# A change to a kernel

A Trainium2 kernel in raw Bass. Each change is traced through the code before it is run; then its result is given, and at the end why.

## The inputs

From the reference program:

~~~python
D_MODEL = 1024
BATCH = 1
SEQ = 128
DEPTH = 1
DEC_BATCH = 1
DEC_SEQ = 1024
PAST_LEN = 128
GRID_W = 64
MLA_HEADS = 8
QK_NOPE = 64
QK_ROPE = 32
V_DIM = 64
Q_LORA = 384
KV_LORA = 256
ROPE_BASE = 10000.0
Q_BLOCK = 128
HG_HEADS = 4
HG_DK = 128
HG_DV = 128
HG_WIDTH = HG_HEADS * HG_DV
HG_CHUNK = 16
D_FF = 2816
CONV_W = 3
EPS = 1e-6
IN_SPLITS = [Q_LORA, KV_LORA, QK_ROPE,
             HG_HEADS * HG_DK,
             HG_HEADS * HG_DK,
             HG_HEADS * HG_DK,
             HG_WIDTH,
             HG_WIDTH,
             D_MODEL,
             D_MODEL]
D_IN = sum(IN_SPLITS)
kernel_name = 'mla_hgrn2_convglu_prefix_diffusion_step'
_drawn_inputs = setup_inputs
def setup_inputs(seed: int = 0) -> dict:
    key = jax.random.key(seed)
    ks = iter(jax.random.split(key, 40))
    def nrm(shape, scale):
        return jax.random.normal(next(ks), shape, jnp.float32) * scale
    def gain(shape):
        return 1.0 + nrm(shape, 0.02)
    D = D_MODEL
    return {
        'x_prompt': nrm((BATCH, SEQ, D), 1.0),
        'x_sample': nrm((DEC_BATCH, DEC_SEQ, D), 1.0),
        'cache_ckv': nrm((DEC_BATCH, DEPTH, PAST_LEN, KV_LORA), 1.0),
        'cache_krope': nrm((DEC_BATCH, DEPTH, PAST_LEN, QK_ROPE), 1.0),
        'state_hgrn_fwd': nrm((DEC_BATCH, DEPTH, HG_HEADS, HG_DK, HG_DV), 0.3),
        'state_hgrn_bwd': nrm((DEC_BATCH, DEPTH, HG_HEADS, HG_DK, HG_DV), 0.3),
        'c': nrm((DEC_BATCH, D), 1.0),
        'c_ctx': nrm((D,), 1.0),
        'w_mod': nrm((DEPTH, D, 6 * D), D ** -0.5),
        'b_mod': nrm((DEPTH, 6 * D), 0.01),
        'g_mix': gain((DEPTH, D)),
        'w_in': nrm((DEPTH, D, D_IN), D ** -0.5),
        'g_q': gain((DEPTH, Q_LORA)),
        'w_uq': nrm((DEPTH, Q_LORA, MLA_HEADS * (QK_NOPE + QK_ROPE)), Q_LORA ** -0.5),
        'g_kv': gain((DEPTH, KV_LORA)),
        'w_ukv': nrm((DEPTH, KV_LORA, MLA_HEADS * (QK_NOPE + V_DIM)), KV_LORA ** -0.5),
        'w_mla_o': nrm((DEPTH, MLA_HEADS * V_DIM, D), (MLA_HEADS * V_DIM) ** -0.5),
        'lb_param': nrm((DEPTH + 1, 2, HG_HEADS * HG_DK), 0.5),
        'g_hg': gain((DEPTH, HG_WIDTH)),
        'w_hg_o': nrm((DEPTH, HG_WIDTH, D), HG_WIDTH ** -0.5),
        'w_out': nrm((DEPTH, D, D), D ** -0.5),
        'g_ffn': gain((DEPTH, D)),
        'w_ffn_in': nrm((DEPTH, D, 2 * D_FF), D ** -0.5),
        'conv_w': nrm((DEPTH, CONV_W, D_FF), CONV_W ** -0.5),
        'conv_b': nrm((DEPTH, D_FF), 0.01),
        'w_ffn_out': nrm((DEPTH, D_FF, D), D_FF ** -0.5),
        'g_final': gain((D,)),
    }
def setup_inputs(seed=0):
    import zlib
    import numpy as np
    out = dict(_drawn_inputs(seed))
    spreads = {}
    factors = {'cache_ckv': 8.0,
     'cache_krope': 8.0,
     'state_hgrn_fwd': 49.656,
     'state_hgrn_bwd': 49.599,
     'b_mod': 3.693,
     'g_mix': 3.286,
     'g_q': 8.0,
     'g_kv': 8.585,
     'g_hg': 8.0,
     'g_ffn': 4.082,
     'conv_b': 36.405,
     'g_final': 7.73}
    for name, (base, spread) in spreads.items():
        noise = np.random.default_rng([zlib.crc32(name.encode()), seed]).standard_normal(out[name].shape)
        drawn = base * np.exp(spread * noise) if base else spread * noise
        out[name] = jnp.asarray(drawn.astype(out[name].dtype))
    for name, factor in factors.items():
        out[name] = (out[name] * factor).astype(out[name].dtype)
    return out
~~~

## The kernel

This version passes the check below. Parts that the changes do not touch are left out, as marked.

~~~python
import numpy as np
import concourse.bass as bass
from concourse import mybir
from contextlib import ExitStack
F32 = mybir.dt.float32
F32R = mybir.dt.float32r
I32 = mybir.dt.int32
ACT = mybir.ActivationFunctionType
ALU = mybir.AluOpType
AX = mybir.AxisListType
P = 128
D = 1024
KD = D // P
TL, TC = 1024, 128
NT = TL + TC
TILES = NT // P
# ... lines 17 to 31 left out
ROWS_A = (("b_mod", 48), ("g_mix", 8), ("g_ffn", 8), ("g_final", 8), ("conv_b", 22), ("g_q", 3),
# ... lines 33 to 35 left out
    at, out = 0, {}
# ... lines 37 to 40 left out
AT_A, NA = starts(ROWS_A)
# ... lines 42 to 44 left out
        self.nc, self.at = nc, offset
# ... lines 46 to 62 left out
class WeightStream:
    def __init__(self, nc, arena, sems, tag):
# ... lines 65 to 70 left out
        self.lo_ready = sems("w_lo_ready")
        self.used = sems("w_used")
    def load(self, sp, c, s, pairs, free=True):
        if free:
            sp.wait_ge(self.lo_ready, c - 1)
# ... lines 76 to 84 left out
    def split_lo(self, pool, s, c, free=True, size=KD * P):
        pool.wait_ge(self.hi_ready, c + 1)
        flat = [t[s][:, :, :].rearrange("p k n -> p (k n)")[:, 0:size] for t in (self.lo, self.raw, self.hi)]
        pool.tensor_tensor(flat[0], flat[1], flat[2], ALU.subtract).then_inc(self.lo_ready, 1)
def gemm_chunk(pe, psum, w_hi, w_lo, x_hi, x_lo, kts, before=None):
    last = None
# ... lines 91 to 100 left out
class Norm:
    def __init__(self, arena, sems, tag, cst, kts, width, rb=None):
        self.cst, self.kts, self.width = cst, kts, width
# ... lines 104 to 118 left out
    def dve_add(self, dve, k):
        dve.wait_ge(self.sq_ready, k + 1)
        if k == 1:
            dve.tensor_tensor(self.acc[:, :], self.sq[0][:, :], self.sq[1][:, :], ALU.add).then_inc(self.acc_ready, 1)
        if k >= 2:
            dve.wait_ge(self.acc_ready, k - 1)
            dve.tensor_tensor(self.acc[:, :], self.acc[:, :], self.sq[k % 2][:, :], ALU.add).then_inc(self.acc_ready, 1)
# ... lines 126 to 130 left out
    def act_std(self, act, psum):
        act.wait_ge(self.sums_ready, 1)
        act.activation(self.stat[:, 0:TILES], psum[:, 0:TILES], ACT.Sqrt, scale=1.0 / self.width,
                       bias=self.cst.eps[:, 0:1]).then_inc(self.std_ready, 1)
# ... lines 135 to 149 left out
        self.ident = arena("ident", [P, P])
        self.ones = arena("ones", [P, P])
        self.eps = arena("eps", [P, 8])
        self.cols_a = arena("cols_a", [P, NA])
        self.cols_b = arena("cols_b", [P, NB])
        self.mod = arena("mod", [P, 48, 2])
        self.gain_mix = arena("gain_mix", [P, KD, 2])
# ... lines 157 to 163 left out
def make_gain(dve, cst, dst, sc, g, done):
    dve.tensor_scalar(dst[:, :, :], cst.mod[:, sc:sc + KD, :], 1.0, None, ALU.add).then_inc(done, 1)
    dve.wait_ge(done, 1)
    dve.tensor_tensor(dst[:, :, :], dst[:, :, :], cst.cols_a[:, AT_A[g]:AT_A[g] + KD].unsqueeze(2).to_broadcast([P, KD, 2]),
                      ALU.mult).then_inc(done, 1)
# ... lines 169 to 231 left out
FREED = freed_counts()
def schedule():
    at = {s: [] for s in range(SLOTS)}
# ... lines 235 to 278 left out
def sibling_view(t, first, n, b):
    base = t[:, 0, first:first + n]
    return bass.AP(base.tensor, base.offset, [base.ap[0], [2 * b, n // (2 * b)], [NT + b, 2], [1, b]])
def halves(t, plane, g, b):
    v = t[:, plane, g * CH:(g + 1) * CH].rearrange("p (n h b) -> p n h b", h=2, b=b)
    return v[:, :, 0, :], v[:, :, 1, :]
def block_totals(t, plane, g, b):
# ... lines 286 to 292 stand in the diff
        w = WeightStream(nc, Arena(nc, base + 2 * KD * NT * 4), sems, "s2")
        first = Arena(nc, base)
# ... lines 295 to 308 stand in the diff
        y = [last(f"a1_y{i}", [P, NT]) for i in range(2)]
        early = Arena(nc, upper)
        tot = [early("tot0", [P, 2, NT])]
        q, kd = early("hg_q", [P, NT]), early("hg_kd", [P, NT])
        qd, kk = early("hg_qd", [P, 2, NT]), early("hg_kk", [P, 2, NT])
        v_raw, gate0 = early("v_raw", [P, NT]), early("hg_gate0", [P, NT])
        early_end = early.at
        k_level = [early(f"k_level{i}", [P, NT]) for i in range(2)]
        v_tok, scores = early("v_tok", [P, TILES, P]), early("hg_scores", [P, TILES, P])
        state = early("hg_state", [P, 2, 8, P])
        gate = [gate0, early("hg_gate1", [P, NT])]
        tot += [early(f"tot{n}", [P, 2, NT >> n]) for n in range(1, LEVELS + 1)]
        w_mod_end = early.at
        ctx_state = early("ctx_state", [P, 2, P])
        masks = early("masks", [P, LEVELS + 1, P], I32)
# ... lines 324 to 329 stand in the diff
        w2_hi = Arena(nc, early_end - NT * 4)("w_chunk2_hi", [P, KD, P], F32R)
        w2_lo = over("w_chunk2_lo", [P, KD, P], F32R)
# ... lines 332 to 342 left out
        psum = ctx.enter_context(nc.psum_tensor("s2_psum", [P, 8, 512], F32))
        b_ps, by_act, by_dve, sig_done = sems("bank_product"), sems("evicted_act"), sems("evicted_dve"), sems("sigmoid_done")
        g_stored = [sems(f"gate_stored{i}") for i in range(SIG_RING)]
        rot_ready = sems("rot_ready")
        sel_step, wm_loaded = sems("sel_step"), [sems(f"wm_loaded{i}") for i in range(2)]
# ... lines 348 to 354 stand in the diff
        mod_ps, mod_row, modt_ps, mod_ready, gain_done = (sems("mod_product"), sems("mod_row_ready"), sems("mod_transposed"),
                                                          sems("mod_ready"), sems("gain_done"))
# ... lines 357 to 385 left out
        def freed(engine, s):
            by, count = FREED[s]
            engine.wait_ge({"dve": by_dve, "act": by_act, "sigmoid": sig_done}[by], count)
        def columns(c):
# ... lines 390 to 392 left out
            if kind == "kv":
                return C_PKV + n * P
# ... lines 395 to 400 stand in the diff
            @block.sync
            def _(sp):
# ... lines 403 to 409 left out
                def load_mod(n):
                    if n >= 2:
                        sp.wait_ge(mod_ps, n - 1)
                    sp.dma_start(w_mod[n % 2][:, :, :], io["w_mod"][:, (4 + n) * 512:(5 + n) * 512]
# ... lines 414 to 421 left out
                def item(kind, h):
# ... lines 423 to 439 left out
                    if kind == "up_load":
                        sp.wait_ge(q_split_done, 1)
# ... lines 442 to 464 stand in the diff
                    c, j = divmod(s, NCH)
                    if j == 0 and 2 < c + 2 < TOTAL:
                        load(c + 2)
                    for kind, h, lv in SCHEDULE[s]:
                        if kind == "mod" and h + 2 < MODS:
                            load_mod(h + 2)
                        if kind == "L" and lv != 1:
                            continue
# ... lines 473 to 475 left out
                    if s == HG_FIRST + 3:
                        sp.wait_ge(mod_ready, 1)
                        for n, (at, g) in enumerate(((2 * KD, 0), (2 * KD, 1), (5 * KD, 0), (5 * KD, 1))):
                            sp.dma_start(io["rows"][n:n + 1, :].rearrange("a (k p) -> p (a k)", p=P),
                                         cst.mod[:, at:at + KD, g], allow_slow_non_contiguous=True).then_inc(rows_out, 16)
# ... lines 481 to 490 left out
                for i in range(SIG_RING):
                    sp.wait_ge(g_stored[i], 16 * sum(slot_kind(s) == "g" and SIG_USE[s][0] % SIG_RING == i for s in SIG_USE))
# ... lines 493 to 497 left out
            def _(pe):
                def product(s, k, n):
                    c, j = divmod(s, NCH)
# ... lines 501 to 503 left out
                def vectors():
                    pe.wait_ge(consts_loaded, 48)
                    pe.transpose(psum[:, 7, 0:NA], rows_a[0:NA, :], cst.ident[0:NA, 0:NA])
                    pe.transpose(psum[:, 7, P:P + NB], rows_b[0:NB, :], cst.ident[0:NB, 0:NB]).then_inc(vec_t, 1)
                def x_tile(t):
                    pe.wait_ge(xs_ready, t + 1)
# ... lines 510 to 552 stand in the diff
                    freed(pe, s - NCH if c > 2 else s - 2 * NCH)
                    for k in range(KD):
                        for n in range(3):
                            last = product(s, k, n)
                    last.then_inc(b_ps, 1)
                def mod_product(n):
# ... lines 559 to 561 left out
                    for i in range(2):
                        for quad in range(4):
                            k = 4 * i + quad
                            last = pe.matmul(psum[32 * quad:32 * quad + 32, 6 + n % 2, :], cc[:, k, :], w_mod[n % 2][:, k, :],
# ... lines 566 to 576 left out
                def item(kind, h, lv):
# ... lines 578 to 676 left out
                    if kind == "cache":
# ... lines 678 to 682 left out
                        pe.transpose(psum[:, 3, 384:384 + ROPE], pkr[r, TL:NT], cst.ident[r, r]).then_inc(cache_t, 1)
# ... lines 684 to 687 left out
                    if kind == "ckv_out":
# ... lines 689 to 691 left out
                        for k in range(2):
                            last = pe.transpose(psum[:, 3, k * P:(k + 1) * P], pqkv[:, 3 + k, TL:NT], cst.ident[:, :])
# ... lines 694 to 696 left out
                    if kind == "q_rb":
                        pe.wait_ge(norm_kv.rb_ready, 1)
                        norm_q.pe_broadcast(pe, psum[:, 5:8, :])
# ... lines 700 to 715 stand in the diff
                    for kind, h, lv in SCHEDULE[s]:
                        item(kind, h, lv)
            @block.scalar
            def _(act):
# ... lines 720 to 726 stand in the diff
                    if c > 2:
                        act.wait_ge(b_ps, 3 * (c - 1))
                    if CHUNKS[c][0] == "kr":
                        act.wait_ge(w.loaded[s], 16 * (c // 2 + 1))
                        act.activation(w.raw[s][:, :, 96:112], w.raw[s][:, :, 80:96], ACT.Copy, scale=-1.0)
                        act.activation(w.raw[s][:, :, 112:128], w.raw[s][:, :, 64:80], ACT.Copy).then_inc(rot_ready, 1)
                        act.wait_ge(rot_ready, 1)
                    w.split_hi(act, s, 16 * (c // 2 + 1), c, False)
                def evict(s):
                    c, j = divmod(s, NCH)
# ... lines 737 to 758 left out
                def item(kind, h, lv):
# ... lines 760 to 792 left out
                    if kind == "S":
                        act.wait_ge(s_ps, h + 1)
                        act.activation(ostat[:, 0:TILES], psum[:, S_BANK, 0:TILES], ACT.Sqrt, scale=1.0 / DK,
                                       bias=cst.eps[:, 0:1]).then_inc(std_ready, 1)
# ... lines 797 to 831 left out
                    if kind == "up_split":
                        act.wait_ge(up_loaded, 16)
                        up.split_hi(act).then_inc(up_hi_ready, 1)
# ... lines 835 to 848 stand in the diff
                    act.wait_ge(h_y, k + 1)
                    act.activation(h_hi[:, k, :], y[k % 2][:, :], ACT.Copy).then_inc(h_hi_ready, 1)
                act.wait_ge(vec_cols, 1)
                act.activation(silu_c[:, :, :].rearrange("p g k -> p (g k)"), cst.cols_b[:, AT_B["c"]:NB],
                               ACT.Silu).then_inc(silu_ready, 1)
# ... lines 854 to 873 stand in the diff
                    for kind, h, lv in SCHEDULE[s]:
                        item(kind, h, lv)
                    if s % NCH == NCH - 1 and 2 < s // NCH + 2 < TOTAL:
                        split(s // NCH + 2)
            @block.gpsimd
            def _(pool):
                def item(kind, h, lv):
                    if kind == "D":
# ... lines 882 to 884 left out
                        pool.tensor_tensor(kd[:, :], kk[:, 0, :], kk[:, 1, :], ALU.add).then_inc(kd_ready, 1)
                    if kind == "K":
# ... lines 887 to 896 left out
                        pool.tensor_tensor(tot[lv][:, :, :], v[:, :, :, 0], v[:, :, :, 1], ALU.mult).then_inc(tot_ready, 1)
                        for g in range(3):
# ... lines 899 to 906 left out
                            pool.tensor_tensor(upper, upper, of_lower, ALU.mult).then_inc(k_upd, 1)
# ... lines 908 to 926 left out
                for t in range(TILES):
                    pool.dma_start(x_rows[t][:, :], io["x"](t)).then_inc(x_loaded[t], 16)
                    if t == 0:
                        pool.memset(cst.ones[:, :], 1.0)
                        pool.memset(cst.eps[:, :], EPS).then_inc(ones_set, 1)
                        pool.memset(cc[:, :, :], 0.0).then_inc(cc_clear, 1)
# ... lines 933 to 935 left out
                pool.tensor_tensor(w2_lo[:, :, :], w.raw[0][:, :, :], w2_hi[:, :, :], ALU.subtract).then_inc(w.lo_ready, 1)
# ... lines 937 to 943 left out
            def _(dve):
                def evict(s):
# ... lines 946 to 948 left out
                    if kind == "q":
# ... lines 950 to 953 left out
                        dve.tensor_tensor(q[:, cols], bank(j), sigt[u % SIG_RING][:, :], ALU.mult).then_inc(by_dve, 1)
                    elif kind == "o":
# ... lines 956 to 961 left out
                        dve.scalar_tensor_tensor(gate[h % 2][:, cols], bank(j), cst.a("g_hg", h), sigt[u % SIG_RING][:, :],
                                                 ALU.mult, ALU.mult).then_inc(by_dve, 1)
# ... lines 964 to 972 left out
                def item(kind, h, lv):
                    if kind == "F":
                        if h > 0:
                            dve.wait_ge(k_upd, UPD * h)
                            dve.wait_ge(kt_ps, 6 * h)
                        dve.wait_ge(by_act, FREED[NCH * CHUNKS.index(("b", h)) + NCH - 1][1])
                        for d in range(2):
                            x = 4 * d + h
                            dve.tensor_scalar(tot[0][:, d, :], tot[0][:, d, :], cst.lb1[:, x:x + 1], cst.lb[:, x:x + 1],
                                              ALU.mult, ALU.add).then_inc(f_step, 1)
                        dve.wait_ge(f_step, 3 * h + 2)
                        dve.tensor_scalar(kk[:, :, :], tot[0][:, :, :], -1.0, 1.0, ALU.mult, ALU.add).then_inc(f_step, 1)
                    if kind == "Q":
# ... lines 986 to 989 left out
                        dve.tensor_tensor(qd[:, 0, :], q[:, :], tot[0][:, 1, :], ALU.mult)
                        dve.tensor_tensor(qd[:, 1, :], q[:, :], tot[0][:, 0, :], ALU.mult).then_inc(in_ready, 1)
                        dve.wait_ge(in_ready, h + 1)
                    if kind == "L":
# ... lines 994 to 998 left out
                        for g in range(3):
# ... lines 1000 to 1013 left out
                            dve.tensor_tensor(upper, upper, of_lower, ALU.mult).then_inc(q_upd, 1)
                            dve.copy_predicated(scores[:, 3 * g:3 * g + 3, :],
                                                masks[:, lv:lv + 1, :].to_broadcast([P, 3, P]), taken).then_inc(a_done, 1)
                    if kind == "U":
                        dve.wait_ge(state_loaded, 32 * h + 32)
                        dve.wait_ge(tot_ready, LEVELS * h + LEVELS)
                        for n in range(14):
# ... lines 1021 to 1026 left out
                            dve.scalar_tensor_tensor(state[:, d, dst, :], state[:, d, src, :], tot[LEVELS][:, d, src:src + 1],
                                                     psum[:, u_bank(v), x * P:(x + 1) * P], ALU.mult, ALU.add).then_inc(s_step, 1)
# ... lines 1029 to 1034 left out
                    if kind == "O":
                        for g in range(3):
# ... lines 1037 to 1040 left out
                            dve.tensor_tensor(gate[h % 2][:, cols], bank(o_bank(g)), gate[h % 2][:, cols],
                                              ALU.mult).then_inc(gated_ready, 1)
# ... lines 1043 to 1057 left out
                    if kind == "cache":
# ... lines 1059 to 1064 left out
                        dve.tensor_tensor(pkr[r, :], pkr[r, :], rope[r, :], ALU.mult).then_inc(rot_part, 1)
                        dve.wait_ge(rot_part, 1)
                        dve.tensor_tensor(key[r, 0:TL], key[r, 0:TL], pkr[r, 0:TL], ALU.add)
                        dve.tensor_tensor(key[r, KEY_CTX:NK], key[r, KEY_CTX:NK], pkr[r, TL:NT], ALU.add).then_inc(key_ready, 1)
                    if kind in ("kv_apply", "q_apply"):
                        norm, first, done, name = (norm_kv, 3, 0, "g_kv") if kind == "kv_apply" else (norm_q, 0, 2, "g_q")
                        dve.wait_ge(norm.rb_ready, 1)
                        for k in range(norm.kts):
                            y = pqkv[:, first + k, :]
                            dve.tensor_tensor(y, y, norm.rb[:, :], ALU.mult).then_inc(scaled, 1)
                            dve.wait_ge(scaled, done + k + 1)
                            dve.tensor_scalar(y, y, cst.a(name, k), None, ALU.mult).then_inc(y_ready, 1)
# ... lines 1077 to 1090 left out
                def bounds_start():
                    dve.tensor_tensor(lbt[:, 0:8], lb0, lb1, ALU.max).then_inc(vec_cols, 1)
                    dve.wait_ge(vec_cols, 2)
                    dve.tensor_tensor(lbt[:, 8:16], lb0, lbt[:, 0:8], ALU.subtract)
                    dve.tensor_tensor(lbt[:, 16:24], lb1, lbt[:, 0:8], ALU.subtract).then_inc(lb_step, 1)
                def bounds_end():
                    dve.wait_ge(lb_exp, 1)
                    dve.tensor_tensor(lbt[:, 0:8], lbt[:, 8:16], lbt[:, 16:24], ALU.add).then_inc(lb_step, 1)
                    dve.wait_ge(lb_step, 2)
                    dve.reciprocal(lbt[:, 0:8], lbt[:, 0:8]).then_inc(lb_step, 1)
                    dve.wait_ge(lb_step, 3)
                    dve.tensor_tensor(cst.lb[:, :], lbt[:, 8:16], lbt[:, 0:8], ALU.mult).then_inc(lb_step, 1)
                    dve.wait_ge(lb_step, 4)
                    dve.tensor_scalar(cst.lb1[:, :], cst.lb[:, :], -1.0, 1.0, ALU.mult, ALU.add).then_inc(lb_step, 1)
                def x_scale(t):
# ... lines 1106 to 1134 stand in the diff
                    for g, (a, b) in enumerate(GROUPS):
                        last = dve.tensor_scalar(y[k % 2][:, a:b], x_t[:, k, a:b], cst.gain_mix[:, k, g:g + 1],
                                                 cst.mod[:, k, g:g + 1], ALU.mult, ALU.add)
                    last.then_inc(h_y, 1)
                def split_h(k):
                    dve.wait_ge(h_hi_ready, k + 1)
                    dve.tensor_tensor(h_lo[:, k, :], y[k % 2][:, :], h_hi[:, k, :], ALU.subtract).then_inc(h_lo_ready, 1)
                dve.wait_ge(vec_t, 1)
                dve.tensor_copy(cst.cols_a[:, :], psum[:, 7, 0:NA])
                dve.tensor_copy(cst.cols_b[:, :], psum[:, 7, P:P + NB]).then_inc(vec_cols, 1)
                dve.wait_ge(vec_cols, 1)
                bounds_start()
                dve.tensor_tensor(sel[:, 0:2], cst.ident[:, 0:2], cst.ident[:, 32:34], ALU.add)
                dve.tensor_tensor(sel[:, 2:4], cst.ident[:, 64:66], cst.ident[:, 96:98], ALU.add).then_inc(sel_step, 1)
                dve.wait_ge(sel_step, 1)
                dve.tensor_tensor(sel[:, 0:2], sel[:, 0:2], sel[:, 2:4], ALU.add).then_inc(sel_step, 1)
                for t in range(TILES):
# ... lines 1152 to 1170 stand in the diff
                        if kind == "mod_t" and h == MODS - 1:
                            dve.wait_ge(modt_ps, MODS)
                            dve.tensor_tensor(cst.mod[:, 2 * KD:6 * KD, :], psum[:, 5, 0:8 * MODS].rearrange("p (j g) -> p j g", g=2),
                                              cst.cols_a[:, 2 * KD:6 * KD].unsqueeze(2).to_broadcast([P, 4 * KD, 2]),
                                              ALU.add).then_inc(mod_ready, 1)
# ... lines 1176 to 1214 left out
class HeadTops:
    def __init__(self, sems, low, cst, q_hi, tops, maxima, mx_hi, mx_lo, banks, order):
        self.low, self.cst, self.banks = low, cst, banks
        self.q_hi, self.tops, self.maxima, self.mx_hi, self.mx_lo = q_hi, tops, maxima, mx_hi, mx_lo
        self.order = order
        self.at = {item: n for n, item in enumerate(order)}
# ... lines 1221 to 1241 left out
    def dve(self, dve, h, kind, u):
# ... lines 1243 to 1259 left out
        if kind == "T":
            dve.wait_ge(self.mx_hi_ready, h + 1)
            dve.scalar_tensor_tensor(self.mx_lo[0:TILES, :], ps[0:TILES, 0:P], -1.0, self.mx_hi[0:TILES, :],
                                     ALU.mult, ALU.subtract).then_inc(self.mx_lo_ready, 1)
# ... lines 1264 to 1271 left out
class UpWeights:
# ... lines 1273 to 1278 left out
    def part(self, x):
# ... lines 1280 to 1307 left out
        last = Arena(nc, end)
# ... lines 1309 to 1315 left out
def stage_attention(nc, io, cst, lower, more, low, up, home):
    with ExitStack() as ctx:
        sems = Signals(nc, ctx, "s4")
# ... lines 1319 to 1341 left out
        part = b_only("q_part", [P, NT])
# ... lines 1343 to 1414 left out
        with nc.Block() as block:
# ... lines 1416 to 1589 left out
            def _(act):
# ... lines 1591 to 1598 left out
                def split_uq_rot(part):
                    lo = uq_lo[:, :, :].rearrange("p k (h n) -> p k h n", n=P)[:, :, UQ_PARTS[part], :]
                    act.wait_ge(uq_lo_ready, part + 1)
# ... lines 1602 to 1687 left out
            def _(dve):
                r = slice(64, 96)
                def unit(kind, x, u):
# ... lines 1691 to 1702 left out
                    if kind == "q":
# ... lines 1704 to 1708 left out
                        dve.tensor_tensor(qst[x % 2][r, a:z], ring(n)[r, 0:z - a], low.rope[r, a:z], ALU.mult).then_inc(rope_part, 1)
                        dve.tensor_tensor(part[r, a:z], ring(n)[96:128, 0:z - a], low.rope[96:128, a:z], ALU.mult).then_inc(u_dve, 1)
# ... lines 1711 to 1725 left out
            def _(pool):
                r = slice(64, 96)
                def split_uq_lo(part):
# ... lines 1729 to 1731 left out
                    for k in range(3):
                        pool.wait_ge(uq_hi_ready, 3 * part + k + 1)
                        last = pool.tensor_tensor(lo[:, k, :, :], raw[:, k, :, :], hi[:, k, :, :], ALU.subtract)
                    last.then_inc(uq_lo_ready, 1)
                def unit(kind, x, u):
                    n = B_AT[kind, x, u]
                    a, z = cut(kind, u)
                    if kind == "q":
# ... lines 1740 to 1745 left out
                        pool.tensor_tensor(qst[x % 2][r, a:z], qst[x % 2][r, a:z], part[r, a:z], ALU.add).then_inc(q_roped, 1)
# ... lines 1747 to 1768 left out
def stage_merge(nc, io, cst, home, m_hi, m_lo, partial):
    with ExitStack() as ctx:
        sems = Signals(nc, ctx, "s6")
# ... lines 1772 to 1775 left out
        psum = [ctx.enter_context(nc.psum_tensor(f"s6_psum{i}", [P, 4, 512], F32)) for i in range(2)]
# ... lines 1777 to 1781 left out
        gated, y_ready, hi_ready, lo_ready = sems("gated"), sems("y_ready"), sems("hi_ready"), sems("lo_ready")
# ... lines 1783 to 1785 left out
        with nc.Block() as block:
            @block.sync
            def _(sp):
# ... lines 1789 to 1798 left out
                def load_x(k):
                    if k >= KB + 2:
                        sp.wait_ge(x_lo_ready, k - KB - 1)
                    for half in range(2):
# ... lines 1803 to 1807 left out
                        sp.dma_start(den[k % 2][to, :], io["rden"][h:h + 1, :].to_broadcast([VD, NT])).then_inc(den_loaded[k % 2], 16)
# ... lines 1809 to 1860 left out
            def _(pool):
# ... lines 1862 to 1865 left out
                def split_y(n):
                    pool.wait_ge(hi_ready, n + 1)
                    pool.tensor_tensor(m_lo[:, n, :], y[n % 2][:, :], m_hi[:, n, :], ALU.subtract).then_inc(lo_ready, 1)
# ... lines 1869 to 1894 left out
            def _(dve):
# ... lines 1896 to 1898 left out
                def normalize(n):
                    dve.wait_ge(den_loaded[n % 2], 32 * (n // 2 + 1))
                    dve.wait_ge(x_loaded[n % 2], 32 * (n // 2 + 1))
                    dve.tensor_tensor(rows[n % 2][:, :], rows[n % 2][:, :], den[n % 2][:, :], ALU.mult).then_inc(quotient, 1)
# ... lines 1903 to 1905 left out
                def gate_chunk(c):
# ... lines 1907 to 1909 left out
                    if half == 1 and n >= 2:
                        dve.wait_ge(lo_ready, n - 1)
                    for j in range(NCH):
# ... lines 1913 to 1915 left out
                        dve.tensor_tensor(dst, psum[c % 2][:, j, 0:CH], gates[c % 2][:, cols], ALU.mult).then_inc(gated, 1)
                    if half == 1:
                        dve.wait_ge(gated, 3 * c + 3)
                        dve.tensor_tensor(y[n % 2][:, :], y[n % 2][:, :], partial[:, n, :], ALU.add).then_inc(y_ready, 1)
# ... lines 1920 to 1946 left out
def stage_out_ffn(nc, io, cst, base, m_hi, m_lo, h_hi, h_lo, home):
    with ExitStack() as ctx:
        sems = Signals(nc, ctx, "s8")
        after_h = base + 2 * KD * NT * 4
        first = Arena(nc, after_h)
# ... lines 1952 to 1961 left out
        w = WeightStream(nc, first, sems, "s8")
# ... lines 1963 to 1999 left out
        sq_done, std_done, rstd_done, xs_ready = sems("sq_done"), sems("std_done"), sems("rstd_done"), sems("xs_ready")
# ... lines 2001 to 2018 left out
        with nc.Block() as block:
            @block.sync
            def _(sp):
# ... lines 2022 to 2046 left out
                for g in range(2):
                    sp.dma_start(gt1[g][:, :], io["rows"][g:g + 1, :].to_broadcast([P, D])).then_inc(rows_in, 16)
# ... lines 2049 to 2372 left out
            def _(dve):
# ... lines 2374 to 2393 left out
                def affine(t):
                    g = group(t)
                    for half in range(2):
                        dve.wait_ge(t_ps, 2 * t + half + 1)
                        if t >= 2:
                            dve.wait_ge(h_lo_ready, t - 1)
                        for k in range(4):
                            f = 4 * half + k
                            last = dve.tensor_scalar(y[t % 2][:, f, :], ps[6 + half][:, k * P:(k + 1) * P],
                                                     cst.gain_ffn[:, f, g:g + 1], cst.mod[:, 3 * KD + f, g:g + 1], ALU.mult, ALU.add)
                        last.then_inc(y_ready, 1)
# ... lines 2405 to 2489 left out
    cst = Constants(persistent)
    base = persistent.at
    half = 2 * KD * NT * 4
# ... lines 2493 to 2510 left out
def constants():
    ident = np.eye(P, dtype=np.float32)
# ... lines 2513 to 2557 left out
    io = {}
    for name, a in arrays.items():
        io[name] = nc.dram_tensor(f"in_{name}", a.shape, mybir.dt.from_np(a.dtype), kind="ExternalInput").ap()
    for name, shape in OUTPUTS:
        flat = (int(np.prod(shape[:-1])), shape[-1])
        io[name] = nc.dram_tensor(f"out_{name}", flat, F32, kind="ExternalOutput").ap()
    for name, rows, cols in (("gates", GATE_CHUNKS * P, NT), ("o_mla", HEADS * P, NT), ("o_hg", HH * DK, NT),
                             ("x1", NT, D), ("rows", 4, D), ("q", HEADS * QH, NT), ("mx", 2 * HEADS, NT), ("rden", HEADS, NT)):
        io[name] = nc.dram_tensor(f"scratch_{name}", (rows, cols), F32, kind=SCRATCH).ap()
    for name, rows, cols in (("k_hi", HEADS * VD, NK), ("k_lo", HEADS * VD, NK), ("v_hi", HEADS * P, 10 * VD), ("v_lo", HEADS * P, 10 * VD)):
        io[name] = nc.dram_tensor(f"scratch_{name}", (rows, cols), F32, kind=SCRATCH).ap()
# ... lines 2569 to 2579 left out
~~~

## The check

Each version is built for the chip and then run in the instruction-level simulator with its race detector on. The run must end, and the outputs must be finite and agree with the reference within bounds. A version can fail by a data race, a semaphore race, a deadlock, NaN or inf, wrong values, a read of memory that it has not written, or a refusal by the build. The simulator fills memory that was never written with NaN and refuses most reads of bytes that still belong to an earlier tile.

## Change 1, to the kernel above

~~~diff
--- before.py
+++ after.py
@@ -286,7 +286,13 @@
     n = CH // (2 * b)
     v = t[:, plane, 2 * n * g:2 * n * (g + 1)].rearrange("p (n h) -> p n h", h=2)
     return [v[:, :, h].unsqueeze(2).to_broadcast([P, n, b]) for h in range(2)]
-HALF_MOD = KD // 2
+QUARTERS = 4
+QW = D // QUARTERS
+QK = KD // QUARTERS
+TAKEN_BY_ACT = (5, 11, 17)
+def takes(n):
+    act = sum(x <= n for x in TAKEN_BY_ACT)
+    return ("act", act) if n in TAKEN_BY_ACT else ("dve", n + 1 - act)
 def stage_project(nc, io, cst, base, upper, h_hi, h_lo, low, up):
     with ExitStack() as ctx:
         sems = Signals(nc, ctx, "s2")
@@ -295,14 +301,15 @@
         x_rows = [first(f"x_rows{t}", [P, D]) for t in range(TILES)]
         assert first.at <= base + KD * NT * 4
         first = Arena(nc, base + KD * NT * 4)
-        piece_a = [first(f"w_mod_a{i}", [P, 4, D]) for i in range(2)]
+        piece_a = [first(f"w_mod_a{i}", [P, KD, 2 * QW]) for i in range(2)]
         rows_a, rows_b = first("rows_a", [P, P]), first("rows_b", [P, P])
-        silu_c, lbt, rstat = first("silu_c", [P, 2, KD]), first("lbt", [P, 24]), first("x_stat", [P, 3, TILES])
+        silu_c, rstat = first("silu_c", [P, 2, KD]), first("x_stat", [P, 3, TILES])
+        scaling = [first(f"x_scaling{i}", [P, P]) for i in range(3)]
         assert first.at <= base + 2 * KD * NT * 4
         first = Arena(nc, upper)
         x_t = first("x_t", [P, KD, NT])
-        pieces = piece_a + [first(f"w_mod_b{i}", [P, 4, D]) for i in range(2)]
-        m_rows = [first(f"m_rows{i}", [P, 2, 512]) for i in range(2)]
+        pieces = piece_a + [first(f"w_mod_b{i}", [P, KD, 2 * QW]) for i in range(2)]
+        m_rows = [first(f"m_rows{i}", [P, 2, QW]) for i in range(2)]
         first_end = first.at
         last = Arena(nc, low.sig_at - 2 * NT * 4 - KD * 32 * 4)
         cc = last("cc", [P, KD, 32])
@@ -324,6 +331,7 @@
         mod_rows = [early(f"mod_rows{i}", [P, 512]) for i in range(2)]
         sel = early("mod_sel", [P, 8])
         ostat = early("ostat", [P, 2 * TILES])
+        lbt = early("lbt", [P, 24])
         assert early.at <= low.sig_at - 2 * NT * 4 - KD * 32 * 4
         over = Arena(nc, early_end)
         w_mod = [over(f"s2_w_mod{i}", [P, KD, 512]) for i in range(2)]
@@ -348,7 +356,8 @@
         consts_loaded, ones_set, vec_t, vec_cols = sems("consts_loaded"), sems("ones_set"), sems("vec_transposed"), sems("vec_columns")
         cc_clear, silu_ready, cc_ready, lb_exp, lb_step = sems("cc_clear"), sems("silu_ready"), sems("cc_ready"), sems("lb_exp"), sems("lb_step")
         x_loaded, sq_done, x_std, x_rstd = [sems(f"x_loaded{t}") for t in range(TILES)], sems("x_sq"), sems("x_std"), sems("x_rstd")
-        xs_ready, xt_ps, xt_ready = sems("x_scaled"), sems("x_transposed"), sems("x_t_ready")
+        xs_ready, xt_ps = sems("x_scaling_ready"), sems("x_transposed")
+        xt_dve, xt_act = sems("x_t_by_dve"), sems("x_t_by_act")
         p_loaded, p_ps, p_rows = [sems(f"piece_loaded{i}") for i in range(4)], sems("piece_product"), sems("piece_rows")
         p_t, p_mod, p_gain = sems("piece_columns"), sems("piece_mod"), sems("piece_gain")
         h_y, h_hi_ready, h_lo_ready = sems("h_y"), sems("h_hi_ready"), sems("h_lo_ready")
@@ -395,6 +404,12 @@
             if kind == "pq":
                 return C_PQ + n * P
             return C_HG + (dict(H_STREAMS)[kind] * HH + n) * P
+        def x_taken(engine, n):
+            by, count = takes(n)
+            engine.wait_ge(xt_act if by == "act" else xt_dve, count)
+        def x_t_done(engine):
+            engine.wait_ge(xt_dve, 2 * TILES - len(TAKEN_BY_ACT))
+            engine.wait_ge(xt_act, len(TAKEN_BY_ACT))
         def places(k, dst):
             return [(dst[:, k, 0:TL], 0, TL), (dst[:, k, KEY_CTX:NK], TL, NT)]
         with nc.Block() as block:
@@ -442,23 +457,21 @@
                         sp.wait_ge(ckv_out_t, 1)
                         sp.dma_start(up.raw[:, :, :], io["w_ukv"].rearrange("(k p) n -> p k n", p=P)).then_inc(up_loaded, 16)
                 def load_piece(i):
-                    half, part = divmod(i, 2)
-                    k = io["w_mod"].rearrange("(k p) n -> p k n", p=P)[:, 4 * part:4 * part + 4, :]
+                    k = io["w_mod"].rearrange("(k p) n -> p k n", p=P)
                     for x in range(2):
-                        at = x * D + half * 512
-                        sp.dma_start(pieces[i][:, :, x * 512:(x + 1) * 512], k[:, :, at:at + 512]).then_inc(p_loaded[i], 16)
+                        at = x * D + i * QW
+                        sp.dma_start(pieces[i][:, :, x * QW:(x + 1) * QW], k[:, :, at:at + QW]).then_inc(p_loaded[i], 16)
                 for dst, name, n in ((cst.ident, "ident", P), (rows_a, "rows_a", NA), (rows_b, "rows_b", NB)):
                     sp.dma_start(dst[0:n, :], io[name]).then_inc(consts_loaded, 16)
                 load_piece(0)
-                load_piece(1)
                 load(0)
                 load(1)
-                load_piece(2)
-                load_piece(3)
+                for i in range(1, QUARTERS):
+                    load_piece(i)
                 load(2)
                 sp.dma_start(masks[:, :, :], io["masks"]).then_inc(masks_loaded, 16)
-                sp.wait_ge(p_ps, 4)
-                sp.wait_ge(p_t, 2)
+                sp.wait_ge(p_ps, QUARTERS)
+                sp.wait_ge(p_t, QUARTERS)
                 load_mod(0)
                 load_mod(1)
                 for s in range(SLOTS):
@@ -510,43 +523,50 @@
                     for half in range(2):
                         n = 2 * t + half
                         if n >= 6:
-                            pe.wait_ge(xt_ready, n - 5)
+                            x_taken(pe, n - 6)
                         for x in range(4):
                             f = 4 * half + x
-                            last = pe.transpose(psum[:, n % 6, x * P:(x + 1) * P], x_rows[t][:, f * P:(f + 1) * P], cst.ident[:, :])
+                            last = pe.matmul(psum[:, n % 6, x * P:(x + 1) * P], x_rows[t][:, f * P:(f + 1) * P],
+                                             scaling[t % 3][:, :], start=True, stop=True)
                         last.then_inc(xt_ps, 1)
                 def piece_product(i):
-                    half, part = divmod(i, 2)
                     pe.wait_ge(p_loaded[i], 32)
                     if i == 0:
                         pe.wait_ge(cc_ready, 1)
-                    if i == 2:
-                        pe.wait_ge(p_mod, 1)
+                    else:
+                        pe.wait_ge(p_rows, i)
+                    for part in range(2):
+                        for quad in range(4):
+                            k = 4 * part + quad
+                            last = pe.matmul(psum[32 * quad:32 * quad + 32, 6, :], cc[:, k, :], pieces[i][:, k, :],
+                                             start=(part == 0), stop=(part == 1))
+                    last.then_inc(p_ps, 1)
+                def piece_columns(i):
+                    pe.wait_ge(p_rows, i + 1)
+                    pe.wait_ge(sel_step, 2)
+                    pe.wait_ge(vec_cols, 1)
+                    if i > 0:
+                        pe.wait_ge(p_mod, i)
                     for x in range(2):
-                        for quad in range(4):
-                            last = pe.matmul(psum[32 * quad:32 * quad + 32, 6 + x, :], cc[:, 4 * part + quad, :],
-                                             pieces[i][:, quad, x * 512:(x + 1) * 512], start=(part == 0), stop=(part == 1))
-                    last.then_inc(p_ps, 1)
-                def piece_columns(half):
-                    pe.wait_ge(p_rows, half + 1)
-                    pe.wait_ge(sel_step, 2)
-                    for x in range(2):
-                        for j in range(4):
-                            a = 8 * x + 2 * j
-                            last = pe.matmul(psum[:, 6, a:a + 2], m_rows[half][:, x, j * P:(j + 1) * P], sel[:, 0:2],
+                        for j in range(QK):
+                            a = 4 * x + 2 * j
+                            last = pe.matmul(psum[:, 7, a:a + 2], m_rows[i % 2][:, x, j * P:(j + 1) * P], sel[:, 0:2],
                                              start=True, stop=True)
                     last.then_inc(p_t, 1)
                 def first_chunks(k):
                     if k == 0:
-                        pe.wait_ge(w.lo_ready, 2)
-                        pe.wait_ge(xt_ready, 2 * TILES)
+                        x_t_done(pe)
                     pe.wait_ge(h_lo_ready, k + 1)
                     for c in range(2):
+                        if k == 0:
+                            pe.wait_ge(w.lo_ready, c + 1)
                         for n in range(3):
                             for j in range(NCH):
                                 last = product(NCH * c + j, k, n)
                                 if k == KD - 1 and n == 2:
                                     last.then_inc(b_ps, 1)
+                        if c == 0 and k + 1 < QUARTERS:
+                            piece_columns(k + 1)
                 def bank_product(s):
                     c, j = divmod(s, NCH)
                     pe.wait_ge(w.lo_ready, c + 1)
@@ -700,16 +720,14 @@
                 vectors()
                 for t in range(TILES):
                     x_tile(t)
-                    if t == 5:
+                    if t == TILES - 3:
                         piece_product(0)
-                piece_product(1)
-                piece_columns(0)
+                    if t == TILES - 2:
+                        piece_columns(0)
                 for k in range(KD):
+                    if k + 1 < QUARTERS:
+                        piece_product(k + 1)
                     first_chunks(k)
-                    if k < 2:
-                        piece_product(2 + k)
-                    if k == 2:
-                        piece_columns(1)
                 for s in range(SLOTS):
                     if s >= 2 * NCH:
                         bank_product(s)
@@ -720,7 +738,7 @@
                 def split(c):
                     s = c % 2
                     if c == 2:
-                        act.wait_ge(p_ps, 4)
+                        act.wait_ge(p_ps, QUARTERS)
                         act.wait_ge(w.loaded[0], 32)
                         act.activation(w2_hi[:, :, :], w.raw[0][:, :, :], ACT.Copy).then_inc(w.hi_ready, 1)
                         return
@@ -835,14 +853,19 @@
                 def x_square(t):
                     act.wait_ge(x_loaded[t], 16)
                     act.activation(y[0][:, 0:D], x_rows[t][:, :], ACT.Square, accum_out=rstat[:, 0, t:t + 1]).then_inc(sq_done, 1)
-                    if t == 0:
-                        act.wait_ge(ones_set, 1)
                     act.wait_ge(sq_done, t + 1)
                     act.activation(rstat[:, 1, t:t + 1], rstat[:, 0, t:t + 1], ACT.Sqrt, scale=1.0 / D,
                                    bias=cst.eps[:, 0:1]).then_inc(x_std, 1)
-                def take_piece(half):
-                    act.wait_ge(p_ps, 2 * half + 2)
-                    act.activation(m_rows[half][:, :, :], psum[:, 6:8, :], ACT.Copy).then_inc(p_rows, 1)
+                def x_take(n):
+                    act.wait_ge(xt_ps, n + 1)
+                    t, half = divmod(n, 2)
+                    act.activation(x_t[:, 4 * half:4 * half + 4, t * P:(t + 1) * P],
+                                   psum[:, n % 6, :].rearrange("p (k n) -> p k n", k=4), ACT.Copy).then_inc(xt_act, 1)
+                def take_piece(i):
+                    act.wait_ge(p_ps, i + 1)
+                    if i >= 2:
+                        act.wait_ge(p_t, i - 1)
+                    act.activation(m_rows[i % 2][:, :, :], psum[:, 6, :].rearrange("p (x n) -> p x n", x=2), ACT.Copy).then_inc(p_rows, 1)
                 def split_h(k):
                     if k == 0:
                         act.wait_ge(xt_ps, 2 * TILES)
@@ -854,20 +877,27 @@
                 act.wait_ge(silu_ready, 1)
                 act.wait_ge(cc_clear, 1)
                 act.activation(cc[:, :, 0:2], silu_c[:, :, :].rearrange("p g k -> p k g"), ACT.Copy).then_inc(cc_ready, 1)
+                act.wait_ge(ones_set, 1)
+                act.activation(m_rows[1][0:1, 0, 0:8], cst.eps[0:1, :], ACT.Sqrt)
+                for t in range(TILES):
+                    x_square(t)
+                    if t == TILES - 2:
+                        take_piece(0)
+                    if 2 * t - 3 in TAKEN_BY_ACT:
+                        x_take(2 * t - 3)
+                split(0)
+                x_take(2 * TILES - 1)
+                split(1)
+                for k in range(KD):
+                    split_h(k)
+                    if k < 2:
+                        take_piece(k + 1)
+                    if k == 3:
+                        take_piece(3)
+                    if k == 5:
+                        split(2)
                 act.wait_ge(lb_step, 1)
                 act.activation(lbt[:, 8:24], lbt[:, 8:24], ACT.Exp).then_inc(lb_exp, 1)
-                for t in range(TILES):
-                    x_square(t)
-                split(0)
-                take_piece(0)
-                split(1)
-                for k in range(3):
-                    split_h(k)
-                take_piece(1)
-                for k in range(3, KD):
-                    split_h(k)
-                    if k == 4:
-                        split(2)
                 act.activation(sigt[0][0:1, 0:8], cst.eps[0:1, :], ACT.Sigmoid)
                 for s in range(SLOTS):
                     evict(s)
@@ -1106,29 +1136,31 @@
                     dve.wait_ge(x_std, t + 1)
                     dve.reciprocal(rstat[:, 2, t:t + 1], rstat[:, 1, t:t + 1]).then_inc(x_rstd, 1)
                     dve.wait_ge(x_rstd, t + 1)
-                    dve.tensor_scalar(x_rows[t][:, :], x_rows[t][:, :], rstat[:, 2, t:t + 1], None, ALU.mult).then_inc(xs_ready, 1)
+                    if t >= 3:
+                        dve.wait_ge(xt_ps, 2 * (t - 2))
+                    dve.tensor_scalar(scaling[t % 3][:, :], cst.ident[:, :], rstat[:, 2, t:t + 1], None, ALU.mult).then_inc(xs_ready, 1)
                 def x_take(t):
-                    for half in range(2):
-                        n = 2 * t + half
+                    for n in (2 * t, 2 * t + 1):
+                        if n in TAKEN_BY_ACT:
+                            continue
+                        half = n % 2
                         dve.wait_ge(xt_ps, n + 1)
                         dve.tensor_copy(x_t[:, 4 * half:4 * half + 4, t * P:(t + 1) * P],
-                                        psum[:, n % 6, :].rearrange("p (k n) -> p k n", k=4)).then_inc(xt_ready, 1)
-                def mod_half(half):
-                    dve.wait_ge(p_t, half + 1)
-                    a = HALF_MOD * half
+                                        psum[:, n % 6, :].rearrange("p (k n) -> p k n", k=4)).then_inc(xt_dve, 1)
+                def mod_quarter(i):
+                    dve.wait_ge(p_t, i + 1)
+                    a = QK * i
                     for x in range(2):
                         f = KD * x + a
-                        last = dve.tensor_tensor(cst.mod[:, f:f + HALF_MOD, :],
-                                                 psum[:, 6, 8 * x:8 * x + 8].rearrange("p (j g) -> p j g", g=2),
-                                                 cst.cols_a[:, f:f + HALF_MOD].unsqueeze(2).to_broadcast([P, HALF_MOD, 2]), ALU.add)
+                        last = dve.tensor_tensor(cst.mod[:, f:f + QK, :],
+                                                 psum[:, 7, 4 * x:4 * x + 4].rearrange("p (j g) -> p j g", g=2),
+                                                 cst.cols_a[:, f:f + QK].unsqueeze(2).to_broadcast([P, QK, 2]), ALU.add)
                     last.then_inc(p_mod, 1)
-                    dve.wait_ge(p_mod, half + 1)
-                    gain, g = cst.gain_mix[:, a:a + HALF_MOD, :], AT_A["g_mix"] + a
-                    dve.tensor_scalar(gain, cst.mod[:, KD + a:KD + a + HALF_MOD, :], 1.0, None, ALU.add).then_inc(p_gain, 1)
-                    dve.wait_ge(p_gain, 2 * half + 1)
-                    dve.tensor_tensor(gain, gain, cst.cols_a[:, g:g + HALF_MOD].unsqueeze(2).to_broadcast([P, HALF_MOD, 2]),
-                                      ALU.mult).then_inc(p_gain, 1)
-                    dve.wait_ge(p_gain, 2 * half + 2)
+                    dve.wait_ge(p_mod, i + 1)
+                    gain, g = cst.gain_mix[:, a:a + QK, :], cst.cols_a[:, AT_A["g_mix"] + a:AT_A["g_mix"] + a + QK]
+                    dve.scalar_tensor_tensor(gain, cst.mod[:, KD + a:KD + a + QK, :], 1.0,
+                                             g.unsqueeze(2).to_broadcast([P, QK, 2]), ALU.add, ALU.mult).then_inc(p_gain, 1)
+                    dve.wait_ge(p_gain, i + 1)
                 def affine(k):
                     if k >= 2:
                         dve.wait_ge(h_lo_ready, k - 1)
@@ -1152,19 +1184,17 @@
                     x_scale(t)
                     if t >= 1:
                         x_take(t - 1)
+                mod_quarter(0)
                 x_take(TILES - 1)
+                x_t_done(dve)
+                for i in range(QUARTERS):
+                    if i:
+                        mod_quarter(i)
+                    affine(QK * i)
+                    affine(QK * i + 1)
+                    split_h(QK * i)
+                    split_h(QK * i + 1)
                 bounds_end()
-                dve.wait_ge(xt_ready, 2 * TILES)
-                mod_half(0)
-                for half in range(2):
-                    if half:
-                        mod_half(1)
-                    first = HALF_MOD * half
-                    affine(first)
-                    for k in range(first, first + HALF_MOD):
-                        if k + 1 < first + HALF_MOD:
-                            affine(k + 1)
-                        split_h(k)
                 for s in range(SLOTS):
                     evict(s)
                     for kind, h, lv in SCHEDULE[s]:
~~~

### Trace

1. Hunks in order.
 - `HALF_MOD` gives way to `QUARTERS=4`, `QW=256`, `QK=2`, `TAKEN_BY_ACT=(5,11,17)` and `takes`.
 - Buffers: pieces become `[P, 8, 512]`, `m_rows` becomes `[P, 2, 256]`, `scaling` ×3 is new, and `lbt` moves to `early`.
 - Semaphores: `xt_ready` splits into `xt_dve` and `xt_act`; helpers `x_taken` and `x_t_done` are added.
 - Sync: quarter loads, in a new order; waits `p_ps` 4 and `p_t` 4.
 - PE: x tiles become matmuls with a diagonal; products use bank 6, columns use bank 7, and both are interleaved with the first chunks.
 - ACT: a Sqrt warm-up, `x_take`, four `take_piece`, and a later Exp.
 - DVE: diagonal scaling, 15 takes, `mod_quarter`, and a later `bounds_end`.

2. Space near h_lo. Does the second `first` arena fit in 36864 B? Pieces take 2×16384=32768, rows 1024, silu 64, stat 108 and scaling 1536. The sum is 35500 plus little padding, so it fits.

3. Upper region, in bytes from `upper`. x_t takes 0..36864, pieces 2 and 3 take 36864..69632, and `m_rows` ends at 73728. `early` has `early_end` at 46080. k_level, v_tok, scores, state and gate1 bring it to 77312. The tot levels, ctx_state, masks, mod_rows, sel and ostat follow, and `lbt` comes after all of them. So `lbt` lies above `first_end` and shares nothing with x_t or the pieces. It grows by 96 B under a printed assert whose limit depends on `low.sig_at`, which is not printed; the growth is small.

4. Overlays written later. `w2_hi` is at 41472..45568, inside piece 2, and its writer waits `act.wait_ge(p_ps, QUARTERS)`. `w_mod` is at 46080..78848, over pieces 2 and 3 and `m_rows`. Sync waits `p_ps` 4 and `p_t` 4, so the last reads of both are done. `w2_lo` starts at 78848, beyond `m_rows`.

5. If h_lo occupies the arena from `base + KD * NT * 4` (its definition is left out), h_lo[k] covers 4608k onward. k=0..2 lie in piece 0, and k=3 (13824..18432) reaches piece 1 at 16384. Is piece 1 still being read? The DVE enters `mod_quarter(1)` first, which waits `p_t` 2. That follows `p_rows` 2, which follows `p_ps` 2. Piece 1 is finished. h_lo[7] starts at 32256 and covers rows, silu, stat and scaling; all were consumed before `xt_ps` 18. `lbt` is no longer there, which matters because `bounds_end` now runs last. h_hi likewise falls over x_rows, and `split_h(0)` waits `xt_ps` 18.

6. x tile values. `matmul(out, x_rows slice, scaling)` gives x^T times diag(rstd): element [f, tok] = x[tok,f]·r[tok]. K=M=N=128 and all operands are fp32. Each 128-column range is a single `start=True, stop=True` product, so clearing the bank's bits harms no accumulation. The ident read on the DVE is ordered by `vec_t`, which follows `consts_loaded` 48. x_rows reach the PE through x_loaded → ACT → x_std → DVE → xs_ready.

7. Ring of `scaling`. At t=3 the DVE waits `xt_ps` 2, tile 0 done; at t=8 it waits 12, tile 5 done. Both equal the last reader of that slot.

8. Bank reuse. For n=6 the PE waits for take 0: xt_dve 1. n=11 needs take 5: `takes(5)` = act 1. n=12 needs take 6: act count 1, so dve 6; the DVE has taken 0..4 and 6, which is six. n=17 needs take 11: act 2. The totals are 15 and 3, as `x_t_done` asks.

9. Can the takes deadlock? ACT takes n=5 after square(4) (2·4−3=5), needing tile 2. At t=7 it runs square(7), take_piece(0), then n=11. take_piece(0) needs piece_product(0), issued after x_tile(6). Tile 6 needs x_std 7 and takes 6 and 7, none of which awaits ACT's take 11. piece_columns(0) comes after tile 7 and needs p_rows 1. Tile 8 needs take 11, which ACT then issues. DVE's `mod_quarter(0)` after x_take(7) needs p_t 1, issued before tile 8. ACT takes 17 after split(0); the weights were requested after piece 0 without waiting on this chain in the shown lines. The cycle suspected here does not exist.

10. The interleaving, k=0: PE piece_product(1) waits p_rows 1, then first_chunks(0) waits h_lo_ready 1 and lo_ready 1. DVE has affine(0), affine(1), split_h(0). ACT has split_h(0), then take_piece(1) with p_ps 2 already issued. columns(1) needs p_rows 2 and p_mod 1, both reachable. Chunk 1 needs lo_ready 2, and split(1) precedes split_h.
 - k=1: piece_product(2); ACT split_h(1), take_piece(2) with p_t 1; columns(2) needs p_mod 2, from mod_quarter(1) on p_t 2.
 - k=2: piece_product(3) needs p_rows 3. h_lo_ready 3 comes after affine(2), affine(3). columns(3) needs p_rows 4: ACT takes piece 3 after split_h(3), whose h_y 4 is issued before DVE's split_h(2). p_mod 3 follows from p_t 3. No cycle.
 - Last: mod_quarter(3) needs p_t 4; affine(6), affine(7) follow.

11. `m_rows` reuse: take_piece(2) waits p_t 1 and take_piece(3) waits p_t 2, the readers of slots 0 and 1. The warm-up write into `m_rows[1]` is on ACT, a strict FIFO queue, well before take_piece(1), with completed and waited ACT work between.

12. PSUM 6 and 7. Products into bank 6 wait `p_rows` i, so ACT has read it. Quadrants are separate accumulation groups with `start` at part 0 only. Bank 7 was read by the vector copies, closed by `vec_cols` 1; later columns wait `p_mod` i. Could mod_product overwrite bank 7 while mod_quarter(3) reads it? first_chunks(6) waits h_lo_ready 7, which the DVE gives after mod_quarter(3). Open sums stay in banks 0..5, if `product` keeps to six banks (its body is left out).

13. Indices. Piece i holds columns x·1024+256i. Column j lands at 4x+2j, and the DVE reads `4 * x:4 * x + 4` into mod[8x+2i ..]. Piece 3 gives mod 6,7 and 14,15. The gain is (mod+1)·g with `ALU.add, ALU.mult`, same as before; `p_mod` and `p_gain` are waited before the pointer-scalar reads.

14. y[0] was ACT's square scratch. affine(0) follows x_std 9. affine(2) waits h_lo_ready 1. x_t from ACT is covered by `x_t_done(dve)`.

15. `bounds_end` late: ACT's Exp waits lb_step 1, issued early by the DVE; the DVE waits lb_exp 1. No ACT step before Exp needs the bounds. Does item F read `lb1` without a wait on lb_step 5? The increment is not waited directly; F waits `by_act` for the last slot of chunk ("b",0), and DVE evictions stand between. The slot order is not fully printed, so a small doubt stays.

16. Weighing: no certain fault was found. The riskiest new access is h_lo[3] over piece 1, closed by `dve.wait_ge(p_t, i + 1)` under the layout assumed in step 5. The residue is the unprinted arena limit and the order before the first F. The forecast is a pass.

Verdict before the run: it passes the check (chance of passing: 85 in 100).

### Result

The version failed with a data race.

~~~text
RaceCondition: Single-core race (core 0)
READ(lb1_58) without proper synchronization with prior op WRITE(lb1_58) which is DVE instruction #81, but this READ is only synchronized with DVE instructions through #80.
Prior Instruction I-6620 : DVE TensorScalarPtr wait:S[s2_lb_step]>=4 out=[dt.float32@lb1_58_set:[[8, 128], [1, 8]]] in=[dt.float32@lb_57_set:[[8, 128], [1, 8]], -1, 1] op0=AluOpType.mult reverse0=False op1=AluOpType.add reverse1=False apply_transpose=False is_tensor_scalar_addr=False is_scalar_tensor_tensor=False is_tensor_tensor_scan=False negate_second_output=False  update:S[s2_lb_step]++1
Current Instruction I-6622 : DVE TensorScalarPtr wait:S[s2_evicted_act]>=6 out=[dt.float32@tot0_113_set:[[2304, 128], [1, 1152]]] in=[dt.float32@tot0_113_set:[[2304, 128], [1, 1152]], dt.float32@lb1_58_set:[[8, 128], [1, 1]], dt.float32@lb_57_set:[[8, 128], [1, 1]]] op0=AluOpType.mult reverse0=False op1=AluOpType.add reverse1=False apply_transpose=False is_tensor_scalar_addr=False is_scalar_tensor_tensor=False is_tensor_tensor_scan=False negate_second_output=False  update:S[s2_f_step]++1
~~~

## Trying a fix

Step 15 names this gap: DVE instruction #81, I-6620, writes `lb1_58` in `bounds_end` as the fifth `lb_step`, and item F's I-6622 reads it after only `s2_evicted_act` >= 6. The moved `bounds_end()` sets it off; it must end by waiting for 5, covering every reader.

~~~diff
--- before.py
+++ after.py
@@ -1133,4 +1133,5 @@
                     dve.wait_ge(lb_step, 4)
                     dve.tensor_scalar(cst.lb1[:, :], cst.lb[:, :], -1.0, 1.0, ALU.mult, ALU.add).then_inc(lb_step, 1)
+                    dve.wait_ge(lb_step, 5)
                 def x_scale(t):
                     dve.wait_ge(x_std, t + 1)
~~~

`bounds_start` gives one increment and `bounds_end` four, so 5 is reached exactly when `cst.lb1` is written, and the wait follows its own producer on the DVE: no cycle arises. `cst.lb` is already covered by the wait for 4. No space changes. The remaining risk is a second fault in a later item or a left-out line, which seems small because the first chunks and their evictions had already been reached. Chance of passing: 90 in 100.

The patched version passed the check.

The pass confirms that the wait for 5 closes the race and that no other fault was behind it in this check; the patched version was not run on a chip. The patch cures the fault and keeps the late place of `bounds_end`. The DVE now waits before its first slot. "it must end by waiting for 5" is too strong: a wait for 5 in item F, before its reads of `cst.lb1`, would serve as well.

## Why change 1 failed

The deciding rule is from the Trainium skill's VectorE page: the DRAIN does not make a same-engine read-after-write safe. Before the change, `dve.wait_ge(p_mod, half + 1)` came after the call and covered the write.

Chip harm is unclear (not run). The page measured stale pointer scalars in the next DVE op. Here `by_act` probably delays the read, since ACT evicts after its Exp. That is timing only; nothing orders the pair.

The trace in hindsight. Step 15 asked the right question, noted that "The increment is not waited directly", and then leaned on "DVE evictions stand between", leaving only "a small doubt". That was assumed. The wait it quoted itself, `by_act` for the last slot of chunk ("b",0), shows that this chunk is evicted by ACT. An intervening DVE eviction would order the pair, for the check, only by way of a wait on an increment from the `lb1` write or a later DVE instruction.

The printed code gave the comparison. `bounds_end` waits `lb_step` at 2, 3 and 4 for its own results but leaves 5 open, and the moved call is followed directly by the slot loop. Listing the DVE waits that had followed the old call (`p_mod`, `p_gain`) would have shown the cover that was lost. Step 16 then kept this place only as residue ("the order before the first F"), named h_lo[3] over piece 1 as the riskiest access, and forecast a pass. The patched version passes with that access unchanged.

To carry over. When a block of DVE work is moved later, check that its last write is still followed by a DVE wait on that write's increment or a later DVE compute instruction's, or by an explicit drain of the DVE, before the first reader. A wait on another engine's count does not serve unless that engine, directly or through another engine, had waited for the write.
